# A change to a kernel

A Trainium2 kernel in raw Bass. Each change is traced through the code before it is run; then its result is given, and at the end why.

## The inputs

From the reference program:

~~~python
D_MODEL = 1024
BATCH = 1
SEQ = 256
DEPTH = 2
CHUNK = 64
CONV_CH = 512
CONV_WIDTH = 3
GLA_HEADS = 4
GLA_DK = 64
GLA_DV = 128
GLA_KW = GLA_HEADS * GLA_DK
GLA_VW = GLA_HEADS * GLA_DV
GATE_RANK = 16
GATE_NORMALIZER = 16.0
GATE_LOG_MIN = -1.0
MIX_WIDTH = CONV_CH + GLA_VW
IN_WIDTH = 3 * CONV_CH + 2 * GLA_KW + 2 * GLA_VW + GATE_RANK
IN_SPLITS = (
    CONV_CH,
    2 * CONV_CH,
    3 * CONV_CH,
    3 * CONV_CH + GLA_KW,
    3 * CONV_CH + 2 * GLA_KW,
    3 * CONV_CH + 2 * GLA_KW + GLA_VW,
    3 * CONV_CH + 2 * GLA_KW + 2 * GLA_VW,
)
D_FF = 2816
N_EXPERTS = 8
TOP_K = 2
D_FF_EXPERT = 2816
N_DENSE = (DEPTH + 1) // 2
N_MOE = DEPTH // 2
DEEPNORM_ALPHA = (2.0 * DEPTH) ** 0.25
DEEPNORM_BETA = (8.0 * DEPTH) ** -0.25
LN_EPS = 1e-5
RMS_EPS = 1e-6
N_A = DEPTH // 2
N_B = DEPTH - N_A
PLE_DIM = 256
FOX_HEADS = 16
FOX_HEAD_DIM = D_MODEL // FOX_HEADS
FOX_IN = 3 * D_MODEL + FOX_HEADS
FOX_GATE_BIAS = 3.0
MLA_HEADS = 16
QK_NOPE_DIM = 128
BLOCK_Q = 128
def setup_inputs(seed=0):
    out = dict(first_inputs(seed))
    for name, value in second_inputs(seed + 1).items():
        if name != "x":
            out[name + "_2"] = value
    return out
def setup_inputs(seed=0):
    import zlib
    import numpy as np
    out = dict(_drawn_inputs(seed))
    spreads = {}
    factors = {'gk_b': 8.0,
     'gla_norm_w': 5.828,
     'ple_b_gate_2': 8.0,
     'fox_b_f_2': 44.576,
     'mla_q_norm_2': 8.0,
     'kv_norm_2': 8.0}
    for name, (base, spread) in spreads.items():
        noise = np.random.default_rng([zlib.crc32(name.encode()), seed]).standard_normal(out[name].shape)
        drawn = base * np.exp(spread * noise) if base else spread * noise
        out[name] = __import__('jax').numpy.asarray(drawn.astype(out[name].dtype))
    for name, factor in factors.items():
        out[name] = (out[name] * factor).astype(out[name].dtype)
    return out
~~~

## The kernel

This version passes the check below. Parts that the changes do not touch are left out, as marked.

~~~python
from contextlib import ExitStack
from functools import partial
import numpy as np
import concourse.bass as bass
from concourse import mybir
F32 = mybir.dt.float32
F32R = mybir.dt.float32r
U32 = mybir.dt.uint32
ALU = mybir.AluOpType
ACT = mybir.ActivationFunctionType
AX = mybir.AxisListType
P = 128
S = 256
T = S // P
D = 1024
# ... lines 16 to 35 left out
EXPERTS = 8
# ... lines 37 to 56 left out
RING = 6
# ... lines 58 to 121 left out
    half = ROPE // 2
# ... lines 123 to 159 left out
        new.free, new.src = self.free + e.get("free", 0), self.src + e.get("src", 0)
# ... lines 161 to 163 left out
def stages():
    plan = [("start", 0), ("ada", 0)]
# ... lines 166 to 183 left out
def build(nc, I, out):
    plan = stages()
    tallies = [Tally()]
    for kind, _ in plan:
        tallies.append(tallies[-1].after(kind))
    steps = [(kind, arg, t, plan[max(i - 1, 0)][0]) for i, ((kind, arg), t) in enumerate(zip(plan, tallies))]
    def woven(i):
        kinds = [plan[j][0] if j < len(plan) else None for j in range(i, i + 4)]
        if kinds[0] == "ln" and kinds[1] == "trs8":
            return i + 1
        if kinds[0] == "ln" and kinds[1:3] == ["mod", "trs8"]:
# ... lines 195 to 200 stand in the diff
    def split_in_tail(i):
        return plan[i][0] == "ffn" and plan[i + 2][0] == "trs8" and plan[i + 3][0] in ("fox", "ple")
    def split_early(i):
        kind, _, n, _ = steps[i + 1]
        if kind in ("gla", "fox", "out1", "out2", "ple", "ffn"):
            return kind, n
        return None, None
    with ExitStack() as ctx:
        def sb(name, cols, dt=F32, rows=P):
            return ctx.enter_context(nc.sbuf_tensor(name, [rows, cols], dt))
        def sem(name):
            return ctx.enter_context(nc.semaphore(name))
        G = ctx.enter_context(nc.psum_tensor("G", [P, 2, 512], F32))
        TB = ctx.enter_context(nc.psum_tensor("TB", [P, 2, 512], F32))
        A = ctx.enter_context(nc.psum_tensor("A", [P, 4, 512], F32))
# ... lines 216 to 225 left out
        small = sb("small", 296)
# ... lines 227 to 230 left out
        crowded = sb("crowded", 1, U32)
# ... lines 232 to 237 left out
        def split_tensor(name, cols, at):
# ... lines 239 to 241 left out
        pick = split_tensor("pick", 2 * S, pack_at)
# ... lines 243 to 252 left out
        l_hi = [sb(f"l_hi{j}", 1024, F32R) for j in range(2)]
        l_lo = [sb(f"l_lo{j}", 1024, F32R) for j in range(2)]
# ... lines 255 to 264 left out
        def C(name):
            a, b = CONST_COLS[name]
            return con[:, a:b]
# ... lines 268 to 279 left out
        src = area(4096, T, D)
# ... lines 281 to 340 left out
        dec = small[:, 52:60].rearrange("p (t a c) -> p t a c", t=T, a=2)
        condT = small[:, 60:68]
        one = small[0:1, 68:69]
        c_row = hbuf[0:1, :]
        nmax = small[:, 76:78]
        rsum = small[:, 80:112].rearrange("p (t h) -> p t h", t=T)
        rinv = small[:, 112:144].rearrange("p (t h) -> p t h", t=T)
        logit = small[:, 144:160].rearrange("p (t e) -> p t e", t=T)
        logit_T = hbuf[0:EXPERTS, 0:S]
        top8 = small[:, 160:176].rearrange("p (t e) -> p t e", t=T)
        gap = small[:, 176:178]
        e2 = small[:, 178:180]
        w1 = small[:, 180:182]
        w2 = small[:, 182:184]
        idxf = small[:, 184:200].rearrange("p (t e) -> p t e", t=T)
        route = small[:, 200:216].rearrange("p (t e) -> p t e", t=T)
        rtmp = small[:, 216:232].rearrange("p (t e) -> p t e", t=T)
        slotid = rtmp
        slot_w = small[:, 248:250]
        member = small[:, 232:248].rearrange("p (t e) -> p t e", t=T)
        amax = small[:, 256:272].rearrange("p (i h) -> p i h", i=PROBS)
# ... lines 362 to 366 left out
        acc_free = sem("acc_free")
        down_used = sem("down_used")
        act_ready = sem("act_ready")
        dve_ready = sem("dve_ready")
        pool_ready = sem("pool_ready")
        src_ready = sem("src_ready")
        dve_step = sem("dve_step")
# ... lines 374 to 443 left out
        moe_lo = sem("moe_hidden_lo_ready")
        moe_packed = sem("moe_packed_out_ready")
# ... lines 446 to 451 stand in the diff
        moe_back = sem("moe_put_back_ready")
        moe_picked = sem("moe_pick_ready")
        moe_gathered = sem("moe_gathered")
        moe_u_hi = sem("moe_u_hi_ready")
        moe_u_lo = sem("moe_u_lo_ready")
        moe_cleared = sem("moe_sum_cleared")
        moe_src_hi = sem("moe_src_hi_ready")
        moe_src_lo = sem("moe_src_lo_ready")
# ... lines 460 to 499 left out
        def linear_bank(c, b):
            return (TB if c % 2 else G)[:, b, :]
        def gla_bank(c, b):
# ... lines 503 to 508 stand in the diff
            return divmod(i, groups)
        def bank_filled(vcols):
# ... lines 511 to 524 left out
        def _(sp):
# ... lines 526 to 693 left out
        def _(pe):
# ... lines 695 to 705 left out
            def mm(o, lhsT, rhs, start, stop):
                return nc.tensor.matmul(o, lhsT, rhs, start=start, stop=stop, skip_group_check=True)
            def tok(t):
                return slice(t * P, (t + 1) * P)
# ... lines 710 to 766 left out
            def keep_clock(count, bank, cols=512):
                for _ in range(count):
                    mm(bank[:, 0:cols], ident, con[:, 0:cols], True, True)
# ... lines 770 to 905 left out
            def run_dense(n, second_half, latent):
# ... lines 907 to 952 left out
                def down_product(j, c):
                    if j == 0:
                        pe.wait_ge(acc_free, n.free)
# ... lines 956 to 1007 left out
            def run_packed(n):
# ... lines 1009 to 1032 left out
                def turn(p, e, u):
# ... lines 1034 to 1039 left out
                    for f in range(unit_chunks(u)):
                        last = nc.tensor.transpose(TB[:, unit % 2, tok(f)], gated[:, unit % 2, tok(f)], ident)
                    last.then_inc(moe_turned, 1)
                def turn_picks(p):
                    for e in range(2):
                        for t in range(T):
                            last = nc.tensor.transpose(TB[:, 1, tok(2 * e + t)],
                                                       pick[:, t * S + e * P:t * S + e * P + P].bitcast(F32), ident)
                    last.then_inc(moe_back_turned, 1)
# ... lines 1049 to 1058 stand in the diff
                    pe.wait_ge(moe_packed, 2 * p + e + 1)
                    pe.wait_ge(moe_packed_lo, 2 * p + e + 1)
                    if t and bank == 2 * e:
                        pe.wait_ge(moe_added, 2 * (2 * p + e) + 1)
                    for half in range(2):
                        cols = slice(half * 512, half * 512 + 512)
                        back = put_back[:, e * S + t * P:e * S + t * P + P]
                        mm(A[:, bank + half, :], back, packed_hi[:, cols], True, False)
                        last = mm(A[:, bank + half, :], back, packed_lo[:, cols], False, True)
                    last.then_inc(moe_scattered, 1)
                def gather(p, j):
                    if j == 0:
                        pe.wait_ge(moe_picked, p + 1)
# ... lines 1072 to 1092 stand in the diff
                        up_piece(p, "gate", e, u, q, 0)
                def ups(p, e, u):
                    unit = p * 2 * UNITS + e * UNITS + u
                    if unit:
# ... lines 1097 to 1112 stand in the diff
                            if u in (1, 2) and (p or e):
                                scatter(*((p, 0) if e else (p - 1, 1)), u - 1, 0 if e else 2)
                            if e == 0 and u == 3:
# ... lines 1116 to 1214 left out
            for index, (kind, arg, n, before) in enumerate(steps):
# ... lines 1216 to 1234 left out
                elif kind == "tr8":
# ... lines 1236 to 1240 left out
                    for t in range(T):
                        keep_clock(fill[t], G[:, 1, :])
                        pe.wait_ge(src_ready, n.src - T + t + 1)
# ... lines 1244 to 1287 left out
                elif kind == "gla":
# ... lines 1289 to 1310 left out
                    def running_sums(t):
                        if t:
                            pe.wait_ge(gla_dec_ready, arg + 1)
                        bank = A[:, 1 - t, :]
                        mm(bank[:, 0:KW], C("cum"), gk[:, t, :], True, True)
                        mm(bank[:, KW:2 * KW], C("suffix"), gk[:, t, :], True, True).then_inc(gla_cum, 1)
# ... lines 1317 to 1343 left out
                    def heads_out(t):
                        pe.wait_ge(gla_state, 2 * arg + t + 1)
                        bank = A[:, 1 - t, :]
# ... lines 1347 to 1358 left out
                    def conv_sum(t):
# ... lines 1360 to 1366 left out
                        mm(o, C("shift2"), proj[:, t, C_H:C_H + CONV], False, True).then_inc(gla_conv, 1)
# ... lines 1368 to 1398 left out
                    if n.free:
                        pe.wait_ge(acc_free, n.free)
                    low_product()
                    linear(n, 6, uhv, ulv, 2, open_banks(n), gla_bank, g_done, True, between=between)
                elif kind in ("out1", "out2"):
                    pe.wait_ge(t_evac, n.tg)
                    pe.wait_ge(acc_free, n.free)
# ... lines 1406 to 1419 left out
                elif kind == "moe":
                    pe.wait_ge(t_evac, n.tg)
                    pe.wait_ge(dve_ready, n.dve)
# ... lines 1423 to 1426 left out
                    with pe.Else():
                        pe.wait_ge(acc_free, n.free)
                        pe.drain().then_inc(moe_used, RING)
                        with pe.Fori(0, PAIRS) as i:
                            run_all(n, i)
                elif kind == "router":
# ... lines 1433 to 1435 left out
                    for k in range(KD):
                        cols = slice(k * EXPERTS, (k + 1) * EXPERTS)
                        last = mm3(G[0:EXPERTS, n.g % 2, 0:S], rout_hi[:, cols], rout_lo[:, cols], uhv[:, k, :], ulv[:, k, :],
                                   k == 0, k == KD - 1)
                    last.then_inc(g_done, 1)
                    pe.wait_ge(g_read, n.g + 1)
                    for t in range(T):
# ... lines 1443 to 1448 stand in the diff
                        open_g(g)
                        last = mm(G[:, g % 2, 0:EXPERTS], C("tri"), member[:, t, :], True, t == 0)
                        if t:
                            mm(G[:, g % 2, 0:EXPERTS], ones, member[:, 0, :], False, True)
# ... lines 1453 to 1458 stand in the diff
                    wv = slot(n.w, KD, KVLORA + ROPE)
                    pe.wait_ge(acc_free, n.free)
# ... lines 1461 to 1464 left out
                elif kind == "kvturn":
                    pe.wait_ge(dve_ready, steps[KV_AT][2].dve + 3)
                    transposes(n.tg, [ckv[:, t, tok(k)] for k in range(2) for t in range(T)])
                    transposes(n.tg + 1, [krd[:, t, :] for t in range(T)])
                elif kind == "fox":
                    pe.wait_ge(t_evac, n.tg)
                    def gate_products(c, q):
                        if (c, q) == (1, 3):
                            pe.wait_ge(gate_lo_ready, 1)
                            pe.wait_ge(s_attn, 64)
                            pe.wait_ge(acc_free, n.free)
# ... lines 1476 to 1483 left out
                        if (c, q) == (3, 3):
                            pe.wait_ge(dve_ready, n.dve + 2)
# ... lines 1486 to 1499 left out
                elif kind == "mla":
# ... lines 1501 to 1503 left out
                    pe.wait_ge(acc_free, n.free)
# ... lines 1505 to 1522 left out
                    pe.wait_ge(dve_ready, n.dve + 3)
# ... lines 1524 to 1532 left out
                elif kind == "ple":
# ... lines 1534 to 1538 left out
                    pe.wait_ge(acc_free, n.free)
# ... lines 1540 to 1548 left out
        def _(act):
# ... lines 1550 to 1552 left out
            def link(ins):
                step[0] += 1
                ins.then_inc(act_step, 1)
                act.wait_ge(act_step, step[0])
            def evac(tg, dst, cols=4 * P, rows=P, func=ACT.Copy, scale=1.0):
                act.wait_ge(t_done, tg + 1)
                nc.scalar.activation(flat(dst), TB[0:rows, tg % 2, 0:cols], func, scale=scale).then_inc(t_evac, 1)
            def log_gate(g, dst, cols):
# ... lines 1561 to 1563 left out
                nc.scalar.activation(dst, dst, ACT.Ln, bias=1.0).then_inc(act_ready, 1)
            def sum_squares(g, t, h, cols, junk, signal):
                ins = nc.scalar.activation(junk, G[:, g % 2, h * cols:(h + 1) * cols], ACT.Square,
                                           accum_out=ssq[:, t, h:h + 1])
                if signal:
                    ins.then_inc(act_ready, 1)
            def attention(tg0, max0):
                for i in range(GROUPS + 2):
                    if i >= 2:
                        evac(tg0 + i - 2, pbT[:, i % 2])
                    if i < GROUPS:
# ... lines 1575 to 1581 left out
                        last.then_inc(act_ready, 1)
# ... lines 1583 to 1598 left out
            def gather_rows(group, bank):
# ... lines 1600 to 1602 left out
                nc.scalar.activation(ada_rows[:, :], bank, ACT.Copy).then_inc(ada_rows_ready, 1)
            def rounder(n, past, third_free, by_tile=False):
                def piece(j, c, q):
# ... lines 1606 to 1628 left out
                    nc.scalar.activation(to[:, :], raw, ACT.Copy).then_inc(hi_ready, 1)
                return piece
            def run_packed(n, next_piece):
                def round_piece(p, at):
                    raw, full, _, _ = raw_piece(n, at)
                    loaded, per_pair = raw_loads(at)
                    act.wait_ge(full, p * per_pair + loaded)
                    nc.scalar.activation(w_hi[at % RING][:, :], raw, ACT.Copy).then_inc(hi_ready, 1)
                def silu(p, e, u, bank, cols):
# ... lines 1638 to 1640 left out
                    nc.scalar.activation(sg[:, 0:cols], G[:, bank, 0:cols], ACT.Silu).then_inc(moe_silu, 1)
                def turned(p, e, u):
# ... lines 1643 to 1645 left out
                    nc.scalar.activation(hth[:, 0:cols], TB[:, unit % 2, 0:cols], ACT.Copy).then_inc(moe_hi, 1)
                def back(p):
# ... lines 1648 to 1650 left out
                    nc.scalar.activation(put_back[:, :], TB[:, 1, :], ACT.Copy) \
                        .then_inc(moe_back, 1)
                def outputs(p, e):
                    if p or e:
                        act.wait_ge(moe_scattered, 2 * (2 * p + e))
                    nc.scalar.activation(packed_hi[:, :], A[:, 2 * e:2 * e + 2, :].rearrange("p h c -> p (h c)"), ACT.Copy) \
                        .then_inc(moe_packed, 1)
# ... lines 1658 to 1664 stand in the diff
                    act.wait_ge(moe_used, p * PAIR + at + 1)
                    if kind == "gate" and q == 3:
                        silu(p, e, u, 0, WCOLS)
# ... lines 1668 to 1701 left out
            def run_all(n, i):
                def round_piece(at):
                    raw, full, _, _ = raw_piece(n, at)
# ... lines 1705 to 1707 left out
                    nc.scalar.activation(w_hi[at % RING][:, :], raw, ACT.Copy).then_inc(hi_ready, 1)
                def behind(at):
# ... lines 1710 to 1712 left out
                    act.wait_ge(moe_used, i * PAIR + (at + 1 + RING))
# ... lines 1714 to 1734 left out
            def run_dense(n, tail):
                piece = dense_rounder(n)
                def silu(c, t):
                    act.wait_ge(g_done, c * 2 + (n.g + t + 1))
                    nc.scalar.activation(sgt[:, t, :], G[:, t, 0:FU], ACT.Silu).then_inc(act_ready, 1)
                def turned(j, c):
                    act.wait_ge(t_done, c + (n.tg + 1))
                    nc.scalar.activation(hth[:, :], TB[:, (n.tg + j) % 2, :], ACT.Copy).then_inc(act_ready, 1)
                def turned_tile(t):
# ... lines 1744 to 1746 left out
                    nc.scalar.activation(hth[:, :].rearrange("p (f s) -> p f s", f=2)[at],
                                         TB[:, tg % 2, :].rearrange("p (f s) -> p f s", f=2)[at], ACT.Copy) \
                        .then_inc(act_ready, 1)
# ... lines 1750 to 1777 left out
            def read_bank(g, dst, cols):
                act.wait_ge(g_done, g + 1)
                nc.scalar.activation(flat(dst), G[:, g % 2, 0:cols], ACT.Copy).then_inc(g_read, 1)
# ... lines 1781 to 1788 left out
            for index, (kind, arg, n, before) in enumerate(steps):
                if kind == "start":
                    act.wait_ge(c_turned, 1)
                    nc.scalar.activation(condT, TB[:, 0, 0:KD], ACT.Silu).then_inc(cond_ready, 1)
# ... lines 1793 to 1834 left out
                elif kind == "gla":
# ... lines 1836 to 1841 left out
                    def exponentials(t):
                        act.wait_ge(gla_cum, T * arg + t + 1)
                        bank = A[:, 1 - t, :]
# ... lines 1845 to 1953 left out
        def _(pool):
# ... lines 1955 to 1985 left out
            def link(ins):
                steps_done[0] += 1
                ins.then_inc(pool_step, 1)
                pool.wait_ge(pool_step, steps_done[0])
# ... lines 1990 to 2009 left out
            for index, (kind, arg, n, _) in enumerate(steps):
# ... lines 2011 to 2014 left out
                elif kind == "ln":
# ... lines 2016 to 2019 left out
                    pool.wait_ge(src_ready, n.src + (4 if folded else 2))
# ... lines 2021 to 2039 left out
        def _(dve):
            V = nc.vector
            step = [0]
            def link(ins):
                step[0] += 1
                ins.then_inc(dve_step, 1)
                dve.wait_ge(dve_step, step[0])
# ... lines 2047 to 2052 left out
            def log_sigmoid(g, scratch, cols, a):
                dve.wait_ge(act_ready, a)
                V.scalar_tensor_tensor(out=scratch, in0=G[:, g % 2, 0:cols], scalar=0.0, in1=scratch,
                                       op0=ALU.min, op1=ALU.subtract).then_inc(g_read, 1)
                dve.wait_ge(g_read, g + 1)
            def mean_eps(t, width, size, a):
                dve.wait_ge(act_ready, a)
                V.tensor_scalar(ve[:, t, 0:width], ssq[:, t, 0:width], 1.0 / size, RMS_EPS,
                                ALU.mult, ALU.add).then_inc(dve_ready, 1)
# ... lines 2062 to 2069 left out
            def attention(n, g0, tg0, max0, fox):
                banks = bank_filled(FOX_D if fox else VH)
                mask = con[:, CONST_COLS["open"][0]:CONST_COLS["causal"][1]]
                for i in range(GROUPS + 4):
                    if i < GROUPS:
# ... lines 2075 to 2080 left out
                        bank = G[:, (g0 + i) % 2].rearrange("p (h s) -> p h s", h=len(heads))
                        shut = (mask if t else C("causal")).unsqueeze(1).to_broadcast([P, len(heads), cols])
                        if fox:
                            V.tensor_tensor(part, bank, shut, ALU.add).then_inc(g_read, 1)
                        else:
                            V.scalar_tensor_tensor(out=part, in0=bank, scalar=float((NOPE + ROPE) ** -0.5), in1=shut,
                                                   op0=ALU.mult, op1=ALU.add).then_inc(g_read, 1)
# ... lines 2088 to 2093 left out
                dve.wait_ge(acc_free, n.free + len(banks))
            def weighted(n, at, t, b, fox):
# ... lines 2096 to 2099 left out
                V.tensor_tensor((src if fox else src2)[:, t, b * 512:(b + 1) * 512].rearrange("p (h d) -> p h d", h=size),
                                A[:, 2 * t + b if fox else b, :].rearrange("p (h d) -> p h d", h=size),
                                rinv[:, t, heads].unsqueeze(2).to_broadcast([P, size, width]), ALU.mult) \
                    .then_inc(acc_free, 1)
            def linear_rest(n, c, q, slots=range(6)):
                at = q % 2
                dve.wait_ge(hi_ready, n.lo + 4 * c + q + 1)
                V.tensor_tensor(l_lo[at][:, :], wide[(n.w + slots[c]) % RW][:, q * 1024:(q + 1) * 1024],
                                l_hi[at][:, :].bitcast(F32), ALU.subtract).then_inc(lo_ready, 1)
            def add_rows(l, group, banks, js=range(4)):
                for j in js:
# ... lines 2111 to 2114 left out
                    V.tensor_tensor(dst, banks[j % len(banks)], dst, ALU.add).then_inc(ada_read, 1)
# ... lines 2116 to 2126 left out
            def resters(n, units, past, by_tile=False):
                def piece(j, c, q):
# ... lines 2129 to 2134 left out
                        count = down_pieces(c, q - 4, units)
                        if by_tile and j == units - 1:
                            to = q - 4
# ... lines 2138 to 2143 stand in the diff
                    V.scalar_tensor_tensor(out=xt, in0=xt, scalar=mv[:, t, 0:1], in1=lnp[:, 0:D],
                                           op0=ALU.subtract, op1=ALU.mult).then_inc(x_centred, 1)
                else:
                    dve.wait_ge(x_centred, T * layer + t + 1)
                    V.scalar_tensor_tensor(out=xt, in0=xt, scalar=rstd[:, t, 0:1], in1=lnp[:, D:2 * D],
                                           op0=ALU.mult, op1=ALU.add).then_inc(x_ready, 1)
            def run_packed(n, next_rest, norm):
                def rest(p, at):
                    dve.wait_ge(hi_ready, n.lo + p * PAIR + at + 1)
                    V.tensor_tensor(w_lo[at % RING][:, :], raw_piece(n, at)[0], w_hi[at % RING][:, :].bitcast(F32),
                                    ALU.subtract).then_inc(lo_ready, 1)
# ... lines 2155 to 2159 left out
                def turned(p, e, u):
# ... lines 2161 to 2163 left out
                    V.tensor_tensor(htl[:, 0:cols], TB[:, unit % 2, 0:cols], hth[:, 0:cols].bitcast(F32),
                                    ALU.subtract).then_inc(moe_lo, 1)
                def add(p, e, t, bank):
# ... lines 2167 to 2171 left out
                    else:
                        V.tensor_tensor(moe_sum[:, t, :], moe_sum[:, t, :], acc, ALU.add).then_inc(moe_added, 1)
                def picks(p):
                    for e in range(2):
                        col = 2 * p + e
                        for t in range(T):
                            last = V.tensor_scalar(pick[:, t * S + e * P:t * S + e * P + P], C("slots"),
                                                   slotid[:, t, col:col + 1], None, ALU.is_equal)
                    last.then_inc(moe_picked, 1)
                def slot_weights(p):
# ... lines 2182 to 2188 stand in the diff
                    V.tensor_tensor(packed_lo[:, :], A[:, 2 * e:2 * e + 2, :].rearrange("p h c -> p (h c)"),
                                    packed_hi[:, :].bitcast(F32), ALU.subtract).then_inc(moe_packed_lo, 1)
# ... lines 2191 to 2197 stand in the diff
                    if kind == "gate" and q == 3 and unit_before(e, u):
                        turned(p, *unit_before(e, u))
                    if kind == "up" and q == 1 and u in (1, 2) and (p or e):
                        add(*((p, 0) if e else (p - 1, 1)), u - 1, 0 if e else 2)
# ... lines 2202 to 2209 left out
                    if kind == "both" and q == 3:
                        product(p, e, u, G[:, 1, FU:2 * FU], FU)
                        if e and p < PAIRS - 1:
                            gathered(p + 1, 0)
                            slot_weights(p + 1)
                    if kind == "down" and e == 1 and u == UNITS - 2:
                        if q == 1:
                            turned(p, 1, UNITS - 1)
                        if q < 3 and p < PAIRS - 1:
                            gathered(p + 1, q + 1)
# ... lines 2220 to 2238 stand in the diff
                            next_rest(0, 0, q)
                    behind(PAIRS - 1, at)
                next_rest(0, 0, 3)
                def last_add(t):
                    add(PAIRS - 1, 1, t, 2 - 2 * t)
                    dve.wait_ge(moe_added, 4 * PAIRS - 1 + t)
                norm(last_add)
            def run_all(n, i):
                def rest(at):
                    dve.wait_ge(hi_ready, i * PAIR + (n.lo + at + 1))
                    V.tensor_tensor(w_lo[at % RING][:, :], raw_piece(n, at)[0], w_hi[at % RING][:, :].bitcast(F32),
                                    ALU.subtract).then_inc(lo_ready, 1)
# ... lines 2251 to 2263 left out
                def behind(at):
# ... lines 2265 to 2267 left out
                    dve.wait_ge(moe_used, i * PAIR + (at + 1 + RING))
# ... lines 2269 to 2287 left out
            def run_dense(n, tail, after_first, dense):
                piece = resters(n, NU, 0, True)
                def product(c, t):
                    dve.wait_ge(act_ready, c * 3 + (n.act + t + 1))
                    V.tensor_tensor(hid[:, 0, t, :], sgt[:, t, :], G[:, t, FU:2 * FU], ALU.mult).then_inc(g_read, 1)
                def turned(j, c):
                    dve.wait_ge(act_ready, c * 3 + (n.act + 3))
                    V.tensor_tensor(htl[:, :], TB[:, (n.tg + j) % 2, :], hth[:, :].bitcast(F32), ALU.subtract) \
                        .then_inc(t_evac, 1)
                def turned_tile(t):
                    tg = n.tg + NU - 1 + t
                    dve.wait_ge(act_ready, n.act + 3 * NU + t)
                    at = (slice(None), slice(None), slice(t * P, (t + 1) * P))
                    V.tensor_tensor(htl[:, :].rearrange("p (f s) -> p f s", f=2)[at],
                                    TB[:, tg % 2, :].rearrange("p (f s) -> p f s", f=2)[at],
                                    hth[:, :].rearrange("p (f s) -> p f s", f=2)[at].bitcast(F32),
                                    ALU.subtract).then_inc(t_evac, 1)
# ... lines 2305 to 2346 left out
            def lower_half(kind, n, i, groups, before=None):
# ... lines 2348 to 2351 left out
                dve.wait_ge(act_ready, n.act + i + 1)
                V.tensor_tensor(lo[at], TB[:, (n.tg + i) % 2, :].rearrange("p (k s) -> p k s", k=4),
                                hi[at].bitcast(F32), ALU.subtract).then_inc(t_evac, 1)
            def modulate(t, row):
                link(V.scalar_tensor_tensor(out=src[:, t, :], in0=mod[:, row + 1, :], scalar=1.0, in1=x[:, t, :],
                                            op0=ALU.add, op1=ALU.mult))
                V.tensor_tensor(src[:, t, :], src[:, t, :], mod[:, row, :], ALU.add).then_inc(src_ready, 1)
            def folded(n, t, row):
# ... lines 2360 to 2363 left out
                V.scalar_tensor_tensor(out=src[:, t, :], in0=src[:, t, :], scalar=rstd[:, t, 0:1], in1=mod[:, row, :],
                                       op0=ALU.mult, op1=ALU.add).then_inc(src_ready, 2)
# ... lines 2366 to 2394 left out
                V.tensor_scalar(ve[:, t, 0:1], mv[:, t, 1:2], (4.0 if arg[0] == "half" else 1.0) * LN_EPS, None,
                                ALU.add).then_inc(dve_ready, 1)
# ... lines 2397 to 2461 left out
            for index, (kind, arg, n, before) in enumerate(steps):
# ... lines 2463 to 2476 left out
                elif kind == "gla":
# ... lines 2478 to 2492 left out
                    def masked(f):
                        dve.wait_ge(gla_scores, 2 * arg + f + 1)
                        V.tensor_tensor(stm[:, f], A[:, f, :].rearrange("p (h i) -> p h i", h=HEADS),
                                        C("cum").unsqueeze(1).to_broadcast([P, HEADS, P]), ALU.mult).then_inc(gla_masked, 1)
# ... lines 2497 to 2511 left out
                    def mean_square(t):
                        dve.wait_ge(gla_squares, T * arg + t + 1)
                        V.tensor_scalar(ve[:, t, 0:HEADS], ssq[:, t, 0:HEADS], 1.0 / DV, RMS_EPS,
                                        ALU.mult, ALU.add).then_inc(dve_ready, 1)
# ... lines 2516 to 2603 left out
                elif kind == "ln":
                    for t in range(T):
# ... lines 2606 to 2608 left out
                        if t:
                            V.tensor_copy(nmax[0:1, 0:1], mv[0:1, 0, 0:1]).then_inc(acc_free, 1)
# ... lines 2611 to 2613 left out
                    dve.wait_ge(src_ready, n.src + 2)
# ... lines 2615 to 2617 left out
                elif kind == "moe":
                    dve.wait_ge(dve_ready, n.dve)
                    full = dve.value_load(crowded[0:1, 0:1], min_val=0, max_val=1)
                    next_rest = resters(steps[index + 3][2], NU, 0, True)
                    norm = partial(woven_norm, index + 1, steps[index + 1][1], steps[index + 1][2], "moe")
                    linked = step[0]
                    with dve.If(full == 0):
# ... lines 2625 to 2630 stand in the diff
                            late_norm(1, part // 2, part % 2)
                        with dve.Fori(0, PAIRS) as i:
# ... lines 2633 to 2636 left out
                elif kind in ("out1", "out2"):
# ... lines 2638 to 2643 left out
                    for p in range(2, 4 * chunks):
# ... lines 2645 to 2647 left out
                        V.tensor_tensor(lo[:, :], wide[(n.w + c) % RW][:, q * 1024:(q + 1) * 1024], hi[:, :].bitcast(F32),
                                        ALU.subtract).then_inc(lo_ready, 1)
                        if arg[0] == "w_out":
                            between(c, q)
                elif kind in ("trs8", "trs16"):
                    groups = 4 if kind == "trs16" else 2
                    if index not in tied:
# ... lines 2655 to 2657 left out
                                if before == "kvdown":
                                    early_rest(index, 1)
                            lower_half(kind, n, i, groups, before)
# ... lines 2661 to 2670 stand in the diff
                    V.tensor_copy(small[:, 144:160], G[:, (n.g + 1) % 2, 0:T * EXPERTS]).then_inc(g_read, 1)
                    dve.wait_ge(g_read, n.g + 2)
                    V.max(top8[:, 0, :], logit[:, 0, :])
                    link(V.max(top8[:, 1, :], logit[:, 1, :]))
                    V.tensor_tensor(gap, top8[:, :, 1], top8[:, :, 0], ALU.subtract).then_inc(dve_ready, 1)
                    V.max_index(idx8[:, 0:8], top8[:, 0, :], logit[:, 0, :])
                    link(V.max_index(idx8[:, 8:16], top8[:, 1, :], logit[:, 1, :]))
                    link(V.tensor_copy(small[:, 184:200], idx8[:, :]))
                    for t in range(T):
                        last = V.tensor_scalar(rtmp[:, t, :], C("experts"), idxf[:, t, 1:2], None, ALU.is_equal)
                    link(last)
                    for t in range(T):
                        last = V.scalar_tensor_tensor(out=member[:, t, :], in0=C("experts"), scalar=idxf[:, t, 0:1],
# ... lines 2684 to 2701 stand in the diff
                        link(V.tensor_tensor(slotid[:, t, :], G[:, g % 2, 0:EXPERTS], member[:, t, :], ALU.mult))
                        if t:
                            link(V.tensor_reduce(gap[:, 0:1], G[:, g % 2, EXPERTS:2 * EXPERTS], AX.X, ALU.max))
                        link(V.tensor_scalar(slotid[:, t, :], slotid[:, t, :], -1.0, None, ALU.add))
                        V.tensor_copy(nmax[0:1, 0:1], G[0:1, g % 2, 0:1]).then_inc(g_read, 1)
                    V.tensor_scalar(crowded[:, :], gap[:, 0:1], float(P), None, ALU.is_gt).then_inc(dve_ready, 1)
                elif kind == "fox":
                    def read_out(c, b):
                        if c < 2:
                            at = 4 * c + 2 * b
                            return V.tensor_scalar(flat(fqT[:, at:at + 2, :]), linear_bank(c, b), FOX_D ** -0.5, None,
                                                   ALU.mult)
# ... lines 2714 to 2721 left out
                    def gate_terms(c, q):
                        if (c, q) == (3, 1):
                            dve.wait_ge(act_ready, n.act + 1)
                            for t in range(T):
                                V.scalar_tensor_tensor(out=fls[:, t, :], in0=A[:, t, 0:FOX_H], scalar=0.0, in1=flt[:, t, :],
                                                       op0=ALU.min, op1=ALU.subtract).then_inc(dve_ready, 1)
                    V.memset(ncT, 0.0).then_inc(gate_cleared, 1)
                    dve.wait_ge(gate_hi_ready, 1)
                    V.tensor_tensor(fgate_lo[:, :], fgate_raw, fgate_hi[:, :].bitcast(F32), ALU.subtract).then_inc(gate_lo_ready, 1)
# ... lines 2731 to 2734 left out
                elif kind == "mla":
# ... lines 2736 to 2756 left out
                    V.tensor_copy(nmax[0:1, 0:1], rstd[0:1, 0, 0:1]).then_inc(dve_ready, 1)
# ... lines 2758 to 2784 left out
~~~

## The check

Each version is built for the chip and then run in the instruction-level simulator with its race detector on. The run must end, and the outputs must be finite and agree with the reference within bounds. A version can fail by a data race, a semaphore race, a deadlock, NaN or inf, wrong values, a read of memory that it has not written, or a refusal by the build. The simulator fills memory that was never written with NaN and refuses most reads of bytes that still belong to an earlier tile. The race detector takes semaphore waits and drains, with what follows from them, as order. Queue order serves between TensorE's matmuls and transposes, except in the row-tile case below; on another engine it does not order a compute instruction's write after an earlier compute instruction's read, whatever the distance. It also counts as data races, when nothing orders them, two engines on one PSUM bank and 32-partition quadrant, reads included; two matmuls from different row tiles of one tiling mode into one bank and quadrant; and two Pool instructions in which different Q7 cores both read or both write the same 16 partitions, the cores being counted from each operand's start partition. A wait on an engine's compute instruction covers its earlier compute instructions. Most reads of SBUF or PSUM bytes last written under another tensor's name are refused, padding included.

## Change 1, to the kernel above

~~~diff
--- before.py
+++ after.py
@@ -195,6 +195,7 @@
             return i + 2
         return None
     KV_AT = [kind for kind, _ in plan].index("kvdown")
+    MOE_AT = [kind for kind, _ in plan].index("moe")
     tied = {woven(i): i for i in range(len(plan)) if woven(i)}
     def late_half(i):
         return i in tied and plan[i + 1][0] in ("ffn", "ple")
@@ -446,6 +447,7 @@
         moe_scattered = sem("moe_scattered")
         moe_added = sem("moe_added")
         moe_packed_lo = sem("moe_packed_out_lo_ready")
+        moe_routed = sem("moe_routing_weights_ready")
         moe_slot_sum = sem("moe_slot_weights_summed")
         moe_slot_w = sem("moe_slot_weights_ready")
         moe_back_turned = sem("moe_put_back_turned")
@@ -503,6 +505,8 @@
             return (G if c % 2 else TB)[:, b, :]
         def ada_loads(l, i):
             return 10 * l + i // RD + 1
+        def gather_bank(j):
+            return 2 * (j % 2)
         def turn_order(i, groups, before):
             if before == "gla":
                 return i % T, groups - 1 - i // T
@@ -1049,10 +1053,13 @@
                 def slot_weights(p):
                     if p:
                         pe.wait_ge(moe_silu, p * 2 * UNITS - 1)
+                    else:
+                        pe.wait_ge(moe_routed, 1)
+                    bank = G[:, 0, :] if p else TB[:, 1, :]
                     for e in range(2):
                         for t in range(T):
                             col = 2 * p + e
-                            last = mm(G[:, 0, e:e + 1], pick[:, t * S + e * P:t * S + e * P + P].bitcast(F32),
+                            last = mm(bank[:, e:e + 1], pick[:, t * S + e * P:t * S + e * P + P].bitcast(F32),
                                       route[:, t, col:col + 1], t == 0, t == 1)
                     last.then_inc(moe_slot_sum, 1)
                 def scatter(p, e, t, bank):
@@ -1072,21 +1079,25 @@
                         if p:
                             pe.wait_ge(moe_added, 2 * (2 * p - 1))
                     for half, evacuated, at in ((l_hi, moe_u_hi, 0), (l_lo, moe_u_lo, 1)):
-                        if p or j:
-                            pe.wait_ge(evacuated, 4 * p + j)
+                        if p or j >= 2:
+                            pe.wait_ge(evacuated, 4 * p + (j if p else j - 1))
+                        if p == 0 and j == 0 and at:
+                            pe.wait_ge(moe_src_lo, T)
+                        bank = at if p else gather_bank(j) + at
                         for cc in range(2):
                             for t in range(T):
-                                last = mm(A[:, at, cc * S:(cc + 1) * S], half[t][:, tok(2 * j + cc)],
+                                last = mm(A[:, bank, cc * S:(cc + 1) * S], half[t][:, tok(2 * j + cc)],
                                           pick[:, t * S:(t + 1) * S], t == 0, t == 1)
                         last.then_inc(moe_gathered, 1)
-                    if j == 0:
+                    if j == 0 and p:
                         slot_weights(p)
                 def gates(p, e, u):
                     unit = p * 2 * UNITS + e * UNITS + u
                     if e == 0 and u == 0:
                         pe.wait_ge(moe_u_hi, 4 * (p + 1))
                         pe.wait_ge(moe_u_lo, 4 * (p + 1))
-                        pe.wait_ge(moe_slot_w, p + 1)
+                        if p:
+                            pe.wait_ge(moe_slot_w, p + 1)
                     if unit:
                         pe.wait_ge(moe_silu, unit)
                     for q in range(4):
@@ -1097,16 +1108,15 @@
                         pe.wait_ge(moe_product, unit)
                     for q in range(4):
                         up_piece(p, "up", e, u, q, 1)
-                pe.wait_ge(acc_free, n.free)
-                keep_clock(6, A[:, 3, :])
                 pe.wait_ge(moe_src_hi, T)
-                pe.wait_ge(moe_src_lo, T)
                 for j in range(4):
                     gather(0, j)
                 for p in range(PAIRS):
                     for e in range(2):
                         for u in range(UNITS - 1):
                             gates(p, e, u)
+                            if (p, e, u) == (0, 0, 0):
+                                slot_weights(0)
                             before = unit_before(e, u)
                             if before:
                                 turn(p, *before)
@@ -1443,6 +1453,8 @@
                         last = nc.tensor.transpose(G[:, (n.g + 1) % 2, t * EXPERTS:(t + 1) * EXPERTS], logit_T[:, tok(t)],
                                                    ident[0:EXPERTS, 0:EXPERTS])
                     last.then_inc(g_done, 1)
+                    pe.wait_ge(acc_free, n.free)
+                    keep_clock(2, A[:, 3, :])
                     pe.wait_ge(dve_ready, n.dve + 2)
                     for t in range(T):
                         g = n.g + 2 + t
@@ -1453,6 +1465,7 @@
                             mm(G[:, g % 2, EXPERTS:2 * EXPERTS], ones, member[:, 0, :], True, False)
                             last = mm(G[:, g % 2, EXPERTS:2 * EXPERTS], ones, member[:, 1, :], False, True)
                         last.then_inc(g_done, 1)
+                    keep_clock(2, A[:, 3, :])
                 elif kind == "kvdown":
                     pe.wait_ge(t_evac, n.tg)
                     wide_ready(n.w)
@@ -1658,7 +1671,8 @@
                 def gathered(p, j):
                     act.wait_ge(moe_gathered, 8 * p + 2 * j + 1)
                     nc.scalar.activation(uh[:, :].rearrange("p (e k s) -> p k e s", e=2, k=KD)[:, 2 * j:2 * j + 2],
-                                         A[:, 0, :].rearrange("p (k e s) -> p k e s", k=2, e=2), ACT.Copy) \
+                                         A[:, 0 if p else gather_bank(j), :].rearrange("p (k e s) -> p k e s", k=2, e=2),
+                                         ACT.Copy) \
                         .then_inc(moe_u_hi, 1)
                 def behind(p, at):
                     kind, e, u, q = PIECES[at]
@@ -2138,6 +2152,24 @@
                     dve.wait_ge(hi_ready, past * 6 + count + n.lo)
                     V.tensor_tensor(w_lo[to][:, :], raw, w_hi[to][:, :].bitcast(F32), ALU.subtract).then_inc(lo_ready, 1)
                 return piece
+            def source_low(t):
+                dve.wait_ge(moe_src_hi, t + 1)
+                V.tensor_tensor(l_lo[t][:, :], src[:, t, :], l_hi[t][:, :].bitcast(F32), ALU.subtract) \
+                    .then_inc(moe_src_lo, 1)
+            def route_weights(n):
+                scratch = rsum[:, :, 0:EXPERTS]
+                dve.wait_ge(act_ready, n.act + 1)
+                link(V.tensor_scalar(w1, e2, 1.0, None, ALU.add))
+                link(V.reciprocal(w1, w1))
+                link(V.tensor_tensor(w2, e2, w1, ALU.mult))
+                for t in range(T):
+                    V.tensor_scalar(scratch[:, t, :], C("experts"), idxf[:, t, 0:1], w1[:, t:t + 1], ALU.is_equal, ALU.mult)
+                    link(V.tensor_scalar(route[:, t, :], C("experts"), idxf[:, t, 1:2], w2[:, t:t + 1],
+                                         ALU.is_equal, ALU.mult))
+                for t in range(T):
+                    last = V.tensor_tensor(route[:, t, :], route[:, t, :], scratch[:, t, :], ALU.add)
+                last.then_inc(moe_routed, 1)
+                dve.wait_ge(moe_routed, 1)
             def late_norm(layer, t, half):
                 xt = x[:, t, :]
                 if half == 0:
@@ -2182,7 +2214,7 @@
                     dve.wait_ge(moe_slot_sum, p + 1)
                     if p:
                         dve.wait_ge(moe_product, p * 2 * UNITS)
-                    V.tensor_copy(slot_w, G[:, 0, 0:2]).then_inc(moe_slot_w, 1)
+                    V.tensor_copy(slot_w, G[:, 0, 0:2] if p else TB[:, 1, 0:2]).then_inc(moe_slot_w, 1)
                     dve.wait_ge(moe_slot_w, p + 1)
                 def output_low(p, e):
                     dve.wait_ge(moe_packed, 2 * p + e + 1)
@@ -2191,7 +2223,8 @@
                 def gathered(p, j):
                     dve.wait_ge(moe_gathered, 8 * p + 2 * j + 2)
                     V.tensor_copy(ul[:, :].rearrange("p (e k s) -> p k e s", e=2, k=KD)[:, 2 * j:2 * j + 2],
-                                  A[:, 1, :].rearrange("p (k e s) -> p k e s", k=2, e=2)).then_inc(moe_u_lo, 1)
+                                  A[:, 1 if p else gather_bank(j) + 1, :].rearrange("p (k e s) -> p k e s", k=2, e=2)) \
+                        .then_inc(moe_u_lo, 1)
                 def behind(p, at):
                     kind, e, u, q = PIECES[at]
                     dve.wait_ge(moe_used, p * PAIR + at + 1)
@@ -2220,19 +2253,25 @@
                     if kind == "down" and u == UNITS - 1 and q == 1:
                         output_low(p, e)
                 picks(0)
-                for q in range(2):
-                    rest(0, q)
-                for j in range(4):
-                    gathered(0, j)
-                    if j == 0:
-                        slot_weights(0)
+                source_low(1)
+                rest(0, 0)
+                gathered(0, 0)
+                gathered(0, 1)
+                rest(0, 1)
+                gathered(0, 2)
+                gathered(0, 3)
+                for at in (2, 3):
+                    rest(0, at)
+                route_weights(steps[MOE_AT - 1][2])
                 for p in range(PAIRS):
                     for at in range(PAIR):
-                        if p == 0 and at < 2:
+                        if p == 0 and at < 4:
                             continue
                         if p or at >= RING:
                             behind(p - 1 if at < RING else p, (at - RING) % PAIR)
                         rest(p, at)
+                        if p == 0 and at == RING - 1:
+                            slot_weights(0)
                 for at in range(PAIR - RING, PAIR):
                     if at == PAIR - 1:
                         for q in range(3):
@@ -2625,6 +2664,7 @@
                         run_packed(n, next_rest, norm)
                     step[0] = linked
                     with dve.Else():
+                        route_weights(steps[index - 1][2])
                         V.memset(moe_sum, 0.0).then_inc(moe_cleared, 1)
                         dve.wait_ge(moe_cleared, 1)
                         for part in range(4):
@@ -2661,10 +2701,6 @@
                         if before != "kvdown":
                             early_rest(index, 1)
                 elif kind == "router":
-                    def source_low(t):
-                        dve.wait_ge(moe_src_hi, t + 1)
-                        V.tensor_tensor(l_lo[t][:, :], src[:, t, :], l_hi[t][:, :].bitcast(F32), ALU.subtract) \
-                            .then_inc(moe_src_lo, 1)
                     dve.wait_ge(g_done, n.g + 1)
                     V.tensor_copy(logit_T, G[0:EXPERTS, n.g % 2, 0:S]).then_inc(g_read, 1)
                     dve.wait_ge(g_done, n.g + 2)
@@ -2684,18 +2720,7 @@
                                                       in1=rtmp[:, t, :], op0=ALU.is_equal, op1=ALU.add)
                     last.then_inc(dve_ready, 1)
                     source_low(0)
-                    dve.wait_ge(act_ready, n.act + 1)
-                    link(V.tensor_scalar(w1, e2, 1.0, None, ALU.add))
-                    link(V.reciprocal(w1, w1))
-                    link(V.tensor_tensor(w2, e2, w1, ALU.mult))
-                    source_low(1)
                     dve.wait_ge(dve_ready, n.dve + 2)
-                    for t in range(T):
-                        link(V.tensor_scalar(rtmp[:, t, :], C("experts"), idxf[:, t, 0:1], w1[:, t:t + 1],
-                                             ALU.is_equal, ALU.mult))
-                        link(V.tensor_scalar(route[:, t, :], C("experts"), idxf[:, t, 1:2], w2[:, t:t + 1],
-                                             ALU.is_equal, ALU.mult))
-                        link(V.tensor_tensor(route[:, t, :], route[:, t, :], rtmp[:, t, :], ALU.add))
                     for t in range(T):
                         g = n.g + 2 + t
                         dve.wait_ge(g_done, g + 1)
~~~

### Trace

1. The hunks, in order.
- `MOE_AT` is a new plan index, and `moe_routed` is a new semaphore. `gather_bank(j)` gives A bank 0 or 2.
- PE `slot_weights(0)` moves to TB bank 1, after `gates(0,0,0)`, and waits for `moe_routed`.
- PE `gather(0,j)` alternates A banks {0,1} and {2,3}, with shifted waits on `moe_u_hi` and `moe_u_lo`. The `moe_src_lo` wait moves inside it.
- The `moe_slot_w` wait in `gates` stays only for p>0.
- The `acc_free` wait and `keep_clock` on A bank 3 move into PE's router.
- ACT and DVE `gathered` follow the new banks.
- DVE gains `source_low` and `route_weights` (scratch in `rsum`). `source_low(1)` and the weights leave the router, and with them goes `dve.wait_ge(act_ready, n.act + 1)`. Pieces 0 to 3 are reordered around the gathers. The Else branch also calls `route_weights`.

2. Gather banks. j=0 writes A0 and A1, and j=1 writes A2 and A3 with no evacuation wait, since both banks are fresh. j=2 returns to A0/A1 after `moe_u_hi >= 1` and `moe_u_lo >= 1`, which are the two evacuations of j=0. j=3 waits for 2, the evacuations of j=1. ACT reads bank 0 or 2 and DVE reads 1 or 3, on `moe_gathered` values 1, 3, 5, 7 and 2, 4, 6, 8, so reader and writer match. For p=1, j=0 the wait is 4, as before, on banks 0 and 1. `gates(0,0,0)` waits for 4 on both counters, so all four banks are drained before later use.

3. `keep_clock` on A3 in the router. Does it overwrite a live bank? `pe.wait_ge(acc_free, n.free)` stands immediately before it. The second call and gather j=1 are TensorE writes in one queue, and the PSUM page gives matmuls program order. `ident` and `con` are constants.

4. TB bank 1 in `slot_weights(0)`. The moe entry waits for `t_evac >= n.tg`, so the last transposes are out. Each column group finishes before the next starts, so the bank-wide `first_mm` clear harms nothing. DVE copies TB1 columns 0:2 on `moe_slot_sum >= 1`, after `rest(0,5)`. The next user of TB1 is the transpose of unit 1, whose `gated` input is a DVE product made by `behind` calls from at=6 onward, later than the `moe_slot_w` wait. The head of `turn` is left out, but it has to wait for that product. The first reader of `slot_w` is also a product after at=5.

5. Does the new order deadlock? PE `gates(0,0,0)` needs pieces 0 to 3. DVE makes 0, the gathers, 1, the gathers, 2, 3, then the routing weights, then 4 and 5, and only then waits for `moe_slot_sum`. PE's sum needs `moe_routed`, which is already issued by then. DVE's `rest` calls need ACT's roundings; ACT's head of `run_packed` is left out, though rounding 0 and 1 and then gathering fits. Nothing before at=6 needs a ring slot back. No printed cycle appears.

6. `route_weights` internally. `w1`, the reciprocal and `w2` are each linked. `scratch[t]` is followed by a linked `route[t]`, and that wait covers both. The final adds end in `moe_routed`, which DVE waits for. `scratch` is `small[80:96]` and `small[96:112]` cut to 8 columns per tile, separate from `slotid` at 216:232. PE reads `route` only after `moe_routed`. Operands are SBUF fp32 with [P,1] scalars, which are legal.

7. Link counts: `route_weights` makes 3 + 2 = 5 links. The If branch starts from `linked`, and Else restores `linked` and also makes 5, so the branches gain equally. In Else `moe_src_lo` stays at 1, and no printed waiter on that side needs 2. `steps[MOE_AT - 1]` has to be the router; the plan lines are left out.

8. The router's removed wait. What did `dve.wait_ge(act_ready, n.act + 1)` order besides `e2`? DVE writes `gap` and increments `dve_ready`. ACT turns `gap` into `e2` and increments `act_ready`. For t=1 DVE then runs `link(V.tensor_reduce(gap[:, 0:1], G[:, g % 2, EXPERTS:2 * EXPERTS], AX.X, ALU.max))`, overwriting column 176 of `small`, which is ACT's input. Before, the `act_ready` wait stood ahead of that write. Now it comes only in `route_weights`, after the router.

9. Is there another path from ACT's exponential to that write? `dve.wait_ge(dve_ready, n.dve + 2)` is DVE's own increment. `g_done` comes from PE, whose printed router waits are `t_evac`, `g_read`, `acc_free` and `dve_ready`; none is printed as following the exponential. The one remaining candidate is `source_low(0)`, through `moe_src_hi >= 1`. It covers the exponential only if ACT issues the exponential before its first source rounding. The ACT router branch is left out. Source rounding depends on `src` alone and can be done while PE forms the logits, whereas the exponential needs the finished top-8. If the rounding comes first, the read and write of `gap` have no order. The printed lines do not close this.

10. Other moved reads. `source_low(1)` now reads `src[:, 1, :]` after `picks(0)` writes `pick`. The placement of `pick` through `pack_at` is left out, so overlap with `src` is unresolved. PE still waits for `moe_src_lo >= T` before reading `l_lo`. `rtmp` is read by the member step and rewritten as `slotid` behind the `n.dve + 2` wait, so removing its scratch use is harmless.

11. Weighing. Bank alternation, TB bank 1, link counts and progress all hold on the printed lines. The weak place is `gap`: its former wait was removed and its reuse for the crowding maximum was kept. Only an unseen ACT order could cover it. The forecast is a write-after-read data race between ACT's exponential and DVE's `tensor_reduce`, held with moderate confidence.

Verdict before the run: it fails with a data race (chance of passing: 47 in 100).

### Result

The version failed with a data race.

~~~text
RaceCondition: Single-core race (core 0)
WRITE(small) without proper synchronization with prior op READ(small) which is Activation instruction #245, but this WRITE is only synchronized with Activation instructions through #243.
Prior Instruction I-15398 : ACT Activation wait:S[dve_ready]>=11 out=[dt.float32@small_set+178:[[296, 128], [1, 2]]] in=[dt.float32@small_set+176:[[296, 128], [1, 2]], 0, 1, 0] func=ActivationFunctionType.Exp  update:S[act_ready]++1
Current Instruction I-20397 : DVE TensorReduce wait:S[dve_step]>=51 out=[dt.float32@small_set+176:[[296, 128], [1, 1]]] in=[dt.float32@G_set+520:[[1024, 128], [1, 8]]] op=AluOpType.max axis=AxisListType.X  update:S[dve_step]++1
~~~

## Trying a fix

Steps 8 and 9 found it: I-20397 is the `tensor_reduce` into `gap` at `small` column 176, I-15398 (Activation #245) the exponential reading 176:178, ordered only through #243. Dropping the router's `act_ready` wait exposed it; restoring that wait at the overwrite suffices and leaves the weights deferred.

~~~diff
--- before.py
+++ after.py
@@ -2727,4 +2727,5 @@
                         link(V.tensor_tensor(slotid[:, t, :], G[:, g % 2, 0:EXPERTS], member[:, t, :], ALU.mult))
                         if t:
+                            dve.wait_ge(act_ready, n.act + 1)
                             link(V.tensor_reduce(gap[:, 0:1], G[:, g % 2, EXPERTS:2 * EXPERTS], AX.X, ALU.max))
                         link(V.tensor_scalar(slotid[:, t, :], slotid[:, t, :], -1.0, None, ALU.add))
~~~

The exponential itself increments `act_ready`, so the wait puts its read of `gap` before the reduction. It is the wait the earlier version made after `source_low(0)`, now no earlier, so no new cycle is expected, and no count or space changes. What remains is a second fault hidden behind this one: the unprinted placement of `pick`, written by `picks(0)` before `source_low(1)`, or the reordered ring and ACT's unprinted head of `run_packed`. Chance of passing: 85 in 100.

The patched version passed the check.

The run confirms that the restored wait removes the reported race and that no further fault shows in the simulator; the patched version was not run on a chip. The patch cures the fault. That `n.act + 1` counts the exponential's increment rests on the left-out ACT lines and tallies; the message shows that the exponential increments `act_ready`, and the passing run supports the count. Next to change 1, the second tile's reduce and what follows it on DVE in the router now come after the exponential; the weights stay deferred. By the printed lines, a scratch column not in use there, such as one of `w1`, could have taken the maximum instead, with the `crowded` comparison reading it there.

## Why change 1 failed

The deciding rule is the one stated in the check: semaphore waits and drains, with what follows from them, give order. DVE's reuse of ACT's input column had none that reached the reader. In the passing kernel `dve.wait_ge(act_ready, n.act + 1)` stood ahead of the reduce and protected it. The Trainium skill's architecture overview calls engines independent and unsynchronised access to one memory a real hazard. A chip could therefore form `e2` from a token count in place of the logit gap if ACT ran late (not run).

The trace in hindsight. The forecast was right. Step 8 decided it: it listed what the removed wait had ordered besides `e2` and found the reduce. Step 9 rested on the left-out ACT router branch and left one way out, that the exponential might precede the source rounding that `moe_src_hi` signals; the message closes it, since DVE's coverage of ACT ends before the exponential. Step 4 (head of `turn`), step 5 (ACT's head of `run_packed`), step 7 (plan lines) and step 10 (placement of `pick` against `src`) also rested on unseen lines. The patched version leaves those parts as they were and passes, which supports them in the simulator for the branch that ran, and no further.

To carry over. When a change moves a wait to a later place, list every access between the old and the new place, and every signal given there on which other engines rely. Check that some other path of waits still orders each of them after the conflicting accesses that the moved wait covered: a write over bytes that another engine reads counts as much as a read of the result that the wait was named for.
